# A change to a kernel

A Trainium2 kernel in raw Bass. Each change is traced through the code before it is run; then its result is given, and at the end why.

## The inputs

From the reference program:

~~~python
D_MODEL = 1024
BATCH = 1
SEQ = 256
DEPTH = 2
GRID_W = 64
CTX_LEN = 256
HEAD_DIM = 64
ROPE_THETA = 10000.0
EPS = 1e-6
NEG_INF = -1e30
Q_BLOCK = 128
POOL_GROUPS = 4
POOL_GROUP_DIM = 64
POOL_DIM = POOL_GROUPS * POOL_GROUP_DIM
POOL_WINDOWS = (2, 4, 8, 16)
B_Q_HEADS = 12
B_KV_HEADS = 4
D_IN_EVEN = POOL_DIM + (B_Q_HEADS + 2 * B_KV_HEADS) * HEAD_DIM
D_MIX_EVEN = POOL_DIM + B_Q_HEADS * HEAD_DIM
C_Q_HEADS = 16
C_KV_HEADS = 4
WINDOW = 128
D_IN_ODD = (C_Q_HEADS + 2 * C_KV_HEADS) * HEAD_DIM
D_MIX_ODD = C_Q_HEADS * HEAD_DIM
PEER_HEADS = 8
PEER_NKEYS = 128
PEER_N_EXPERTS = PEER_NKEYS * PEER_NKEYS
PEER_DKEY = 256
PEER_TOPK = 16
PEER_CHUNK = 128
N_EVEN = (DEPTH + 1) // 2
N_ODD = DEPTH // 2
kernel_name = "hybrid_pool_gqa_swa_peer_dit"
_drawn_inputs = setup_inputs
def setup_inputs(seed: int = 0) -> dict:
    key = jax.random.key(seed)
    ks = jax.random.split(key, 24)
    D = D_MODEL
    nrm = jax.random.normal
    f32 = jnp.float32
    return {
        "x": nrm(ks[0], (BATCH, SEQ, D), f32),
        "c": nrm(ks[1], (BATCH, D), f32),
        "ctx": nrm(ks[2], (BATCH, CTX_LEN, D), f32),
        "c_ctx": nrm(ks[3], (D,), f32),
        "ada_w": nrm(ks[4], (DEPTH, D, 6 * D), f32) * (0.5 * D ** -0.5),
        "ada_b": nrm(ks[5], (DEPTH, 6 * D), f32) * 0.02,
        "norm1_g": 1.0 + 0.05 * nrm(ks[6], (DEPTH, D), f32),
        "norm2_g": 1.0 + 0.05 * nrm(ks[7], (DEPTH, D), f32),
        "final_g": 1.0 + 0.05 * nrm(ks[8], (D,), f32),
        "e_w_in": nrm(ks[9], (N_EVEN, D, D_IN_EVEN), f32) * D ** -0.5,
        "e_q_norm_g": 1.0 + 0.05 * nrm(ks[10], (N_EVEN, HEAD_DIM), f32),
        "e_k_norm_g": 1.0 + 0.05 * nrm(ks[11], (N_EVEN, HEAD_DIM), f32),
        "e_pool_w": nrm(ks[12], (N_EVEN, POOL_GROUPS, POOL_GROUP_DIM, POOL_GROUP_DIM), f32) * POOL_GROUP_DIM ** -0.5,
        "e_pool_scale": 1.0 + 0.1 * nrm(ks[13], (N_EVEN, POOL_DIM), f32),
        "e_w_out": nrm(ks[14], (N_EVEN, D_MIX_EVEN, D), f32) * D_MIX_EVEN ** -0.5,
        "o_w_in": nrm(ks[15], (N_ODD, D, D_IN_ODD), f32) * D ** -0.5,
        "o_sink": nrm(ks[16], (N_ODD, C_Q_HEADS), f32) * 0.5,
        "o_w_out": nrm(ks[17], (N_ODD, D_MIX_ODD, D), f32) * D_MIX_ODD ** -0.5,
        "p_w_q": nrm(ks[18], (DEPTH, D, PEER_HEADS * PEER_DKEY), f32) * D ** -0.5,
        "p_keys1": nrm(ks[19], (DEPTH, PEER_NKEYS, PEER_DKEY // 2), f32) * (PEER_DKEY // 2) ** -0.5,
        "p_keys2": nrm(ks[20], (DEPTH, PEER_NKEYS, PEER_DKEY // 2), f32) * (PEER_DKEY // 2) ** -0.5,
        "p_u": nrm(ks[21], (DEPTH, PEER_N_EXPERTS, D), f32) * D ** -0.5,
        "p_v": nrm(ks[22], (DEPTH, PEER_N_EXPERTS, D), f32),
    }
def setup_inputs(seed=0):
    import zlib
    import numpy as np
    out = dict(_drawn_inputs(seed))
    spreads = {}
    factors = {'e_q_norm_g': 3.848, 'e_k_norm_g': 4.708, 'o_sink': 32.169}
    for name, (base, spread) in spreads.items():
        noise = np.random.default_rng([zlib.crc32(name.encode()), seed]).standard_normal(out[name].shape)
        drawn = base * np.exp(spread * noise) if base else spread * noise
        out[name] = jnp.asarray(drawn.astype(out[name].dtype))
    for name, factor in factors.items():
        out[name] = (out[name] * factor).astype(out[name].dtype)
    return out
~~~

## The kernel

This version passes the check below. Parts that the changes do not touch are left out, as marked.

~~~python
from contextlib import ExitStack
import concourse.bass as bass
from concourse import mybir
F32 = mybir.dt.float32
U32 = mybir.dt.uint32
I32 = mybir.dt.int32
ALU = mybir.AluOpType
ACT = mybir.ActivationFunctionType
AX = mybir.AxisListType
P = 128
# ... lines 11 to 17 stand in the diff
QOFF = (256, 0)
KOFF, VOFF, DIN = 1024, 1280, 1536
CW = 512
# ... lines 21 to 34 left out
SCALE = HD ** -0.5
LOWEST = -3.0e38
MASKED = -1e30 / SCALE
SH1, SC1, G1, SH2, SC2, G2 = range(6)
HALVES = 12
PAIR01 = 9
ORDER = ((2, 3, 0, 1), (0, 1))
ALONE = (False, True)
HEAD_FIRST = False
def units(l):
    return [(tt, h) for tt in range(2) for h in range(0, QH[l], 2)]
def att_close(l, st, lo, n, between):
    s = [("attA", l, st, lo), ("attA", l, st, lo + 1), ("attM", l, st, lo), ("attM", l, st, lo + 1), ("attR", l, st, lo)]
    for i in range(lo, n):
        s += [("attA", l, st, i + 2)] if i + 2 < n else []
        s += [("attB", l, st, i)]
        s += [("attC", l, st, i - 1)] if i > lo else []
        s += [("attM", l, st, i + 2)] if i + 2 < n else []
        s += [("attR", l, st, i + 1)] if i + 1 < n else []
        s += [("attV", l, st, i - 1)] if i > lo else []
        s += between.get(i, [])
    return s + [("attC", l, st, n - 1), ("attV", l, st, n - 1)]
def att_wide(f, l, st, start, lo, hi):
    for i in range(lo, hi):
        n = start + i - lo
        f.setdefault(n + 3, []).append(("attV", l, st, i))
        f.setdefault(n + 2, []).extend([("attR", l, st, i), ("attB", l, st, i), ("attC", l, st, i)])
        f.setdefault(n + 1, []).append(("attM", l, st, i))
        f.setdefault(n, []).append(("attA", l, st, i))
# ... lines 64 to 89 left out
def first_choice(l, tiles, then=()):
# ... lines 91 to 127 left out
def fills0():
# ... lines 129 to 206 left out
    put(f, 102, ("hT", 1, 1, (0,)))
    for n, c in zip((103, 105, 107), (2, 0, 1)):
        put(f, n, ("in", 1, c, (0,)))
# ... lines 210 to 224 stand in the diff
    return s + first_choice(1, first)
def fills1():
    first, second = (0,), (1,)
# ... lines 228 to 260 left out
    return f
SCHEDULE = front0() + gather_stages(0, fills0()) + front1() + gather_stages(1, fills1()) + [("normA", 1, 3, 1), ("normB", 1, 3, 1)]
AT = {s: i for i, s in enumerate(SCHEDULE)}
# ... lines 264 to 270 stand in the diff
    w = []
    for i, s in enumerate(SCHEDULE):
        k, n = s[0], []
        if k == "prep":
            n = [(("rows",), "act", i, 1), (("keys",), "act", i, 1)]
        elif k in ("ada", "in", "poolA", "poolB"):
            n = [(s, "act", i, len(s[3]) if k == "in" else 1)]
        elif k == "adaT":
            n = [(s, "dve", AT[("adaD",) + s[1:]], 1)]
        elif k == "hT":
            n = [(s + (jj,), "act", i, 1) for jj in range(2 * len(s[3]))]
        elif k == "tqk":
            n = [(s + (j,), "act", i, 1) for j in range(2 if s[3] == "q" else 1)]
# ... lines 284 to 292 stand in the diff
            n = [(s, "dve", AT[("outD",) + s[1:]], len(s[2]))]
        elif k == "score":
            n = [(s + (a, h), "act", i, 1) for a in "QR" for h in s[3]]
        elif k == "ixT":
            n = [(s, "dve", AT[("ixD",) + s[1:]], 1)]
# ... lines 298 to 305 left out
    banks, before, user, freed = {}, {}, {}, {b: (-1, b) for b in range(4)}
# ... lines 307 to 311 left out
        before[name] = sorted({user[x] for x in b if x in user}, key=str)
# ... lines 313 to 323 left out
LAST_USE = {first: last for last, first in KEPT.items()}
# ... lines 325 to 334 left out
    sums = [AT["experts", l, ORDER[l][0], 1, 0] for l in range(DEPTH)]
# ... lines 336 to 339 left out
        at, last = AT[name[:-1]], AT[LAST_USE.get(name[:-1], name[:-1])]
# ... lines 341 to 358 left out
class Count:
    def __init__(self, sem, names):
        self.sem, self.pos = sem, {n: i + 1 for i, n in enumerate(names)}
    def at(self, *name):
        return self.pos[name]
def program(nc, t):
# ... lines 365 to 367 left out
    with es:
        def sb(name, shape, dt=F32):
            return es.enter_context(nc.sbuf_tensor(name, shape, dt))
        def sem(name):
            return es.enter_context(nc.semaphore(name))
        X = sb("X", [P, 4, D])
        H = sb("H", [P, 4, D])
        HT = sb("HT", [P, KC, 4 * P])
        BC = sb("BC", [P, 5, D])
        SCR = sb("SCR", [P, 4096])
# ... lines 378 to 381 left out
        BCF = BC[:, 0:3, :].rearrange("p a b -> p (a b)")
        QKVL = BCF.rearrange("p (t n) -> p t n", t=2)
        QNC = BCF[:, 0:1536].rearrange("p (t n) -> p t n", t=2)
        UN = RING[:, 2, 0:512].rearrange("p (t n) -> p t n", t=2)
        KN = [r_.rearrange("p (t n) -> p t n", t=2) for r_ in (RING[:, 2, 512:1024], H[:, 0, 0:512])]
        VC = sb("VC", [P, 2, 256])
        KTS = [[r_.rearrange("p (c n) -> p c n", c=NKV) for r_ in rows]
               for rows in ((BC[:, 3, :], H[:, 1, :]), (H[:, 1, :], BC[:, 4, :]))]
        YT = [[r_.rearrange("p (c n) -> p c n", c=8) for r_ in rows]
              for rows in ((H[:, 0, :], SCR[:, 1024:2048], RING[:, 0, :], H[:, 0, :] if ALONE[0] else RING[:, 1, :]),
                           (H[:, 0, :], SCR[:, 3072:4096] if ALONE[1] else SCR[:, 0:1024]))]
        SC = SCR[:, :].rearrange("p (t s n) -> p t s n", t=2, s=16)
        PR = {(0, CTX): SCR[:, 2048:3072], (0, LAT): SCR[:, 0:1024], (1, LAT): SCR[:, 2048:4096]}
        PT = {(0, CTX): SCR[:, 3072:4096], (0, LAT): H[:, 3, :], (1, LAT): H[:, 2:4, :].rearrange("p a b -> p (a b)")}
# ... lines 396 to 401 stand in the diff
        OH3 = OHR[:, :].rearrange("p (k n) -> p k n", n=NCAND)
        OH = OH3.rearrange("p (h k) n -> p h k n", h=2)
        T2 = OHR[:, 0:1280]
        R1 = H[0:96, 0, 512:640]
        R2 = H[0:48, 0, 640:768]
        CT = sb("CT", [P, 144])
# ... lines 408 to 412 left out
        MOD = sb("MOD", [P, DEPTH, 48, 2])
# ... lines 414 to 416 left out
        PS = sb("PS", [P, 2])
        ident = sb("ident", [P, P])
        MK = sb("MK", [P, 2, P])
# ... lines 420 to 448 left out
        A = sb("A", [P, 2, TOPK])
        GA = sb("GA", [P, 2, TOPK])
        WT = sb("WT", [P, 2, TOPK])
        acc = es.enter_context(nc.psum_tensor("acc", [P, 2, D], F32))
        wk = es.enter_context(nc.psum_tensor("wk", [P, 4, 512], F32))
# ... lines 454 to 458 left out
        act_evac, dve_evac = sem("act_evac"), sem("dve_evac")
# ... lines 460 to 462 left out
        sumsq = Count(sem("sumsq"), norms)
        sqrted = Count(sem("sqrted"), norms)
        normed = Count(sem("normed"), [s[1:] for s in named("normB")])
        ropes = named("rope")
        hsumsq = Count(sem("hsumsq"), [s for s in ropes if s[4] == 0])
# ... lines 468 to 476 stand in the diff
        chosen = Count(sem("chosen"), topks)
        scores_used = Count(sem("scores_used"), topks)
        u_in = [sem(f"u_in{i}") for i in range(NU)]
        v_in = [sem(f"v_in{i}") for i in range(NV)]
        dotted, gelud, weighted, vsum, updated = (sem(n) for n in ("dotted", "gelud", "weighted", "vsum", "updated"))
        dch, ach = sem("dch"), sem("ach")
# ... lines 483 to 486 left out
        def evac(name):
            if name in act_count:
                return act_evac, act_count[name]
            if name in dve_count:
                return dve_evac, dve_count[name]
            return expd.sem, expd.at(*name[1:])
        def made(name):
            return product, work[name] + 1
# ... lines 495 to 506 stand in the diff
                return WR[:, slot, :, :]
            if slot in RSLOTS:
                r = 2 * RSLOTS.index(slot)
# ... lines 510 to 512 left out
            r = EARLY_ROWS[slot - WSLOTS]
            return RING[:, r:r + 2, :].rearrange("p a b -> p (a b)").rearrange("p (k n) -> p k n", k=KC // 2)
        def block_used(name):
            name = LAST_USE.get(name[:-1], name[:-1]) + name[-1:]
# ... lines 517 to 522 stand in the diff
            return next(s for s in named("hT") if s[1:3] == (l, which) and tile in s[3])
        def evicted_in(l, col, tile):
            return evac(next(s for s in named("in") if s[1:3] == (l, col // CW) and tile in s[3]))
        block = es.enter_context(nc.Block())
        @block.sync
        def _(sp):
# ... lines 529 to 534 left out
            for dst, src in rows:
                sp.dma_start(dst, src).then_inc(loaded["rows"], 16)
# ... lines 537 to 541 left out
            for i, name in enumerate(BLOCKS):
                slot, _, before = SLOTS[i]
                if i == 2:
                    sp.dma_start(X[:, 2:4, :], ctx_d[0].rearrange("(a p) d -> p a d", p=P)).then_inc(loaded["ctx"], 16)
# ... lines 546 to 637 left out
        def _(dve):
            last = [None, 0]
            def op(ins, s=None, value=None):
                if s is None:
                    last[1] += 1
                    ins.then_inc(dch, 1)
                    last[0] = (dch, last[1])
                else:
                    ins.then_inc(s, 1)
                    last[0] = (s, value)
            def after():
                dve.wait_ge(*last[0])
            def taken(ins, name):
                op(ins, *evac(name))
            def ready(name):
                dve.wait_ge(*made(name))
# ... lines 654 to 665 left out
            def dots(c, q):
                for s in range(4 * q, 4 * q + 4):
                    dve.wait_ge(u_in[s % NU], 16 * (2 * c + s // NU + 1))
                    nc.vector.scalar_tensor_tensor(out=U[:, s % NU, :], in0=U[:, s % NU, :], scalar=1.0,
                                                   in1=acc[:, 1, :], op0=ALU.mult, op1=ALU.mult,
                                                   accum_out=A[:, c % 2, s:s + 1]).then_inc(dotted, 1)
                last[0] = (dotted, c * TOPK + 4 * q + 4)
            def update(l, tile):
# ... lines 674 to 676 left out
                if n == 0:
                    dve.wait_ge(*evac(("bc", 0, CTX, G2, 1)))
                elif (l, tile) in ((0, 0), (1, 0)):
                    dve.wait_ge(*evac(("bc", l, LAT, G2, 1)))
                nc.vector.tensor_tensor(acc[:, 0, :], acc[:, 0, :], g2, ALU.mult).then_inc(updated, 1)
                dve.wait_ge(updated, 2 * n + 1)
                nc.vector.tensor_tensor(X[:, tile, :], X[:, tile, :], acc[:, 0, :], ALU.add).then_inc(updated, 1)
                last[0] = (updated, 2 * n + 2)
            def expand(out, rows, nh):
                return nc.vector.tensor_tensor(out.rearrange("p h (j k) -> p h j k", j=8),
                                               rows.unsqueeze(2).to_broadcast([P, nh, 8, TOPK]),
                                               M8[:, :].unsqueeze(1).unsqueeze(3).to_broadcast([P, nh, 8, TOPK]), ALU.mult)
            n0, n1 = ((2,) if ALONE[0] else (2, 3)), ((0,) if ALONE[1] else (0, 1))
            norm_after = {(0, 2, 2): ("hT", 0, 1, (2, 3), 3), (0, 2, 3): ("hT", 0, 1, (0, 1) if ALONE[0] else (2, 3), 3),
                          (0, 1, 0): ("hT", 0, 2, n0, 2 * len(n0) - 1), (0, 1, 1): ("hT", 0, 2, n0, 2 * len(n0) - 1),
# ... lines 692 to 698 stand in the diff
                if kind == "prep":
                    op(nc.vector.memset(EPT[:, :], EPS))
                    op(nc.vector.memset(SIL[:, :, :], 0.0))
# ... lines 702 to 708 left out
                    op(nc.vector.tensor_reduce(out=M8[:, :], in_=ident[:, :].rearrange("p (b j) -> p j b", j=8),
                                               axis=AX.X, op=ALU.add))
                    op(nc.vector.tensor_reduce(out=S16[:, :].rearrange("p (r g) -> p r g", r=4),
                                               in_=ident[:, :].rearrange("p (g r j) -> p r g j", g=4, r=4), axis=AX.X, op=ALU.add))
                    op(nc.vector.tensor_reduce(out=SEL[:, :], in_=ident[:, :].rearrange("p (g s) -> p s g", g=4)[:, 0:2, :],
                                               axis=AX.X, op=ALU.add))
# ... lines 715 to 733 left out
                elif kind == "adaD":
# ... lines 735 to 738 left out
                    bias = CT[:, 48 + 48 * l + 4 * k:48 + 48 * l + 4 * k + 4].unsqueeze(2).to_broadcast([P, 4, 2])
                    add = nc.vector.tensor_tensor(cols, bank(name)[:, 0:8].rearrange("p (k s) -> p k s", s=2), bias, ALU.add)
# ... lines 741 to 772 left out
                elif kind == "rope":
# ... lines 774 to 796 left out
                    if st == CTX:
                        dve.wait_ge(loaded["small"], 112)
                        (lo, hi, q), = groups
                        op(nc.vector.tensor_tensor(R, R, GN[:, q, :].unsqueeze(1).to_broadcast([P, nh, HD]), ALU.mult),
                           roped.sem, roped.at(l, tile, which))
# ... lines 802 to 811 left out
                    else:
# ... lines 813 to 818 left out
                        op(nc.vector.tensor_tensor(R, R, a2, ALU.add), roped.sem, roped.at(l, tile, which))
                elif kind == "attM":
# ... lines 821 to 826 left out
                    op(nc.vector.tensor_reduce(out=m[:, 0, :], in_=att_scores(name), axis=AX.X, op=ALU.max))
                    after()
                    if l == 0:
                        op(nc.vector.tensor_scalar(m[:, 1, :], m[:, 0, :], -SCALE, None, ALU.mult),
# ... lines 831 to 846 stand in the diff
                    op(nc.vector.reciprocal(m[:, 2, :], m[:, 2, :]))
                    after()
                    p = probs(PR, l, st, i)
                    for hh in range(2):
# ... lines 851 to 853 left out
                    op(ins, scaled.sem, scaled.at(l, st, i))
                elif kind == "attV":
                    _, l, st, i = s
# ... lines 857 to 863 stand in the diff
                    dve.wait_ge(*evac(("bc", l, tiles[0] // 2, G1, 1)))
                    ready(name)
                    cols = slice(b * CW, (b + 1) * CW)
                    for a in range(len(tiles)):
# ... lines 868 to 874 left out
                elif kind == "topk":
                    _, l, tile, heads, part = s
                    name = s[:4]
                    tt, nh = tile % 2, len(heads)
# ... lines 879 to 883 left out
                    if part == 0:
                        dve.wait_ge(*evac(score_of(l, tile, heads[-1])))
                        topk16([(TV[:, side, h % 2, :], TI[:, side, h % 2, :], SC[:, tt, 2 * h + side, :])
                                for h in heads for side in range(2)])
                        op(nc.vector.tensor_scalar(TF[:, 0, hs, :], TI[:, 0, hs, :], float(NKEYS), float(l * NEXP), ALU.mult, ALU.add),
                           scores_used.sem, scores_used.at(*name))
# ... lines 890 to 950 left out
        def _(act):
            def taken(ins, name):
                ins.then_inc(act_evac, 1)
            def ready(name):
                act.wait_ge(*made(name))
            for s in SCHEDULE:
# ... lines 957 to 972 left out
                elif kind == "hT":
# ... lines 974 to 977 left out
                    for jj in range(2 * len(tiles)):
# ... lines 979 to 981 left out
                        for c in range(each):
                            j = each * jj + c
                            ins = nc.scalar.activation(HT[:, j, tiles[0] * P:tiles[0] * P + n], bank(name)[:, c * n:c * n + n], ACT.Identity,
                                                       bias=MOD[:, l, shift * 8 + j, st:st + 1],
                                                       scale=MOD[:, l, scale * 8 + j, st:st + 1])
                        taken(ins, name)
                elif kind == "in":
                    _, l, c, tiles = s
# ... lines 990 to 995 left out
                    for a, tile in enumerate(tiles):
                        tt = tile % 2
# ... lines 998 to 1008 left out
                elif kind == "poolB":
# ... lines 1010 to 1012 left out
                    for tt in range(2):
                        ins = nc.scalar.activation(YT[0][2 * st + tt][o:o + 64, g // 2, :], bank(s)[o:o + 64, tt * P:tt * P + P], ACT.Copy,
                                                   scale=PS[o:o + 64, g // 2:g // 2 + 1])
                    taken(ins, s)
                elif kind == "rope" and s[4] == 0:
                    act.wait_ge(hsumsq.sem, hsumsq.at(*s))
                    nh = {"qk": 16, "q": 12, "k": 4}[s[3]]
                    nc.scalar.activation(HS[:, 0:nh], HS[:, 0:nh], ACT.Sqrt, bias=EPT[:, :], scale=1.0 / HD).then_inc(hsqrt.sem, 1)
                elif kind == "tqk":
                    _, l, tile, which = s
                    cols = slice(tile * P, tile * P + P)
                    if (l, tile // 2) == (1, CTX):
                        act.wait_ge(updated, 4)
                    for j in range(2 if which == "q" else 1):
                        ready(s + (j,))
                        n = min(4, QH[l] // 2 - 4 * j) if which == "q" else NKV
                        dst = HT[:, 4 * j:4 * j + n, cols] if which == "q" else KTS[l][tile // 2][:, :, (tile % 2) * P:(tile % 2) * P + P]
                        taken(nc.scalar.activation(dst, bank(s + (j,))[:, 0:n * P].rearrange("p (c n) -> p c n", c=n), ACT.Copy), s + (j,))
                elif kind == "attM":
# ... lines 1032 to 1056 stand in the diff
                    if (l, v) == (1, G2):
                        act.wait_ge(updated, 8)
                    if (l, st, v) == (0, LAT, G1):
                        act.wait_ge(*evac(("out", 0, (3,) if ALONE[0] else (2, 3), D // CW - 1)))
                    if (l, v) == (1, G1):
                        act.wait_ge(*evac(("out", 0, (0, 1), D // CW - 1)))
# ... lines 1063 to 1065 left out
                elif kind == "score":
                    _, l, tiles, heads = s
# ... lines 1068 to 1073 left out
                    for h in heads:
                        ready(s + ("R", h))
                        if was:
                            act.wait_ge(scores_used.sem, max(scores_used.at(*choice(was[0], x, h)) for x in was[1:]))
                        taken(nc.scalar.activation(SC[:, t0:t0 + n, 2 * h:2 * h + 2, :],
                                                   bank(s + ("R", h))[:, 0:2 * n * P].rearrange("p (a s n) -> p a s n", a=n, s=2), ACT.Copy), s + ("R", h))
                elif kind == "topk" and s[4] == 2:
                    act.wait_ge(shifted.sem, shifted.at(*s[:4]))
                    sv = SV[:, s[3][0] % 2:s[3][-1] % 2 + 1, :]
                    nc.scalar.activation(sv, sv, ACT.Exp).then_inc(texp.sem, 1)
# ... lines 1084 to 1091 left out
        def _(pe):
            n_work = [0]
            def begin(name):
                i = work[name]
                assert i == n_work[0], (name, WORK[n_work[0]])
                n_work[0] += 1
                for b in BEFORE[name]:
                    pe.wait_ge(*evac(b))
                return bank(name) if BANKS[name] else None
            def done(ins):
                ins.then_inc(product, 1)
# ... lines 1103 to 1106 left out
            def tr(out, in_, k=P):
                return nc.tensor.transpose(out, in_, ident[0:k, 0:k])
# ... lines 1109 to 1124 left out
            for s in SCHEDULE:
# ... lines 1126 to 1158 left out
                elif kind == "hT":
                    _, l, which, tiles = s
# ... lines 1161 to 1170 left out
                elif kind == "in":
                    _, l, c, tiles = s
                    pe.wait_ge(*evac(turned_in(l, 1, tiles[-1]) + (2 * len(turned_in(l, 1, tiles[-1])[3]) - 1,)))
# ... lines 1174 to 1183 left out
                elif kind == "tqk":
                    _, l, tile, which = s
                    st, tt = tile // 2, tile % 2
                    if (l, st) == (1, CTX):
                        pe.wait_ge(*evicted_in(l, KOFF, tile))
                    else:
                        pe.wait_ge(roped.sem, roped.at(l, tile, "qk" if (l, tile, "qk") in roped.pos else which))
                    for j in range(2 if which == "q" else 1):
                        o = begin(s + (j,))
                        for i in range(4 * j, min(4 * j + 4, QH[l] // 2)) if which == "q" else range(NKV):
# ... lines 1194 to 1197 left out
                            else:
                                src = QKVL[:, tt, KOFF + i * HD:KOFF + (i + 1) * HD] if st == LAT else KN[l][:, tt, i * HD:(i + 1) * HD]
                                for q0 in (0, 64):
                                    ins = nc.tensor.matmul(o[q0:q0 + 64, cols], src, ident[:, :], start=True, stop=True)
                        done(ins)
                elif kind == "attA":
# ... lines 1204 to 1223 stand in the diff
                    done(ins)
                elif kind == "attB":
# ... lines 1226 to 1264 stand in the diff
                    q0 = 64 * (g % 2)
                    pe.wait_ge(loaded["pm"], 16 if st == CTX else 32)
                    pe.wait_ge(*evicted_in(0, 0, 2 * st))
                    o = begin(s)
# ... lines 1269 to 1272 left out
                elif kind == "poolB":
                    _, st, g = s
                    q0 = 64 * (g % 2)
                    pe.wait_ge(loaded["small"], 112)
                    pe.wait_ge(*evac(("poolA", st, g)))
                    o = begin(s)
                    done(nc.tensor.matmul(o[q0:q0 + 64, 0:256], PW[q0:q0 + 64, g // 2, :], PL[st][q0:q0 + 64, g // 2, :], start=True, stop=True))
                elif kind == "bc":
                    _, l, st, v = s
                    pe.wait_ge(*evac(("adaT", l, 2 * v + 1)))
                    for hf in range(2):
                        o = begin(s + (hf,))
                        for i in range(4):
                            j = 4 * hf + i
                            ins = nc.tensor.matmul(o[:, i * P:i * P + P], MOD[:, l, v * 8 + j, st:st + 1].to_broadcast([P, P]), ident[:, :],
                                                   start=True, stop=True)
                        done(ins)
# ... lines 1290 to 1296 stand in the diff
                    for jh in range(2):
                        w = weights(s + (jh,))
                        for a, tile in enumerate(tiles):
# ... lines 1300 to 1305 left out
                elif kind == "score":
                    _, l, tiles, heads = s
                    n = len(tiles) * P
                    pe.wait_ge(*evac(turned_in(l, 2, tiles[-1]) + (2 * len(turned_in(l, 2, tiles[-1])[3]) - 1,)))
# ... lines 1310 to 1318 left out
                    for h in heads:
                        pe.wait_ge(*evac(s + ("Q", h)))
# ... lines 1321 to 1327 left out
                elif kind == "ixT":
                    _, l, tile, heads = s
                    pe.wait_ge(chosen.sem, chosen.at("topk", l, tile, heads))
# ... lines 1331 to 1366 left out
    for axis, coord in enumerate((pos // grid_w, pos % grid_w)):
# ... lines 1368 to 1397 left out
~~~

## The check

Each version is built for the chip and then run in the instruction-level simulator with its race detector on. The run must end, and the outputs must be finite and agree with the reference within bounds. A version can fail by a data race, a semaphore race, a deadlock, NaN or inf, wrong values, a read of memory that it has not written, or a refusal by the build. The simulator fills memory that was never written with NaN and refuses most reads of bytes that still belong to an earlier tile.

## Change 1, to the kernel above

~~~diff
--- before.py
+++ after.py
@@ -11,7 +11,7 @@
 D = 1024
 KC = D // P
 DEPTH = 2
-LAT, CTX = 0, 1
+LAT, CTX, PART = 0, 1, 2
 HD = 64
 NKV = 4
 QH = (12, 16)
@@ -210,15 +210,16 @@
     put(f, 110, ("rope", 1, 0, "qk", 1))
     put(f, 111, ("rope", 1, 0, "qk", 2))
     put(f, 113, ("tqk", 1, 0, "q"), ("tqk", 1, 0, "k"))
+    att_wide(f, 1, PART, 114, 0, 8)
     return f
 def front1():
     lat, second = (0, 1), (1,)
     first = (0,) if ALONE[1] else lat
     s = [("normA", 1, 1, 1), ("ada", 1, 4), ("ada", 1, 5), ("normB", 1, 1, 1), ("hT", 1, 1, second), ("adaT", 1, 4), ("adaT", 1, 5),
          ("in", 1, 2, second), ("adaD", 1, 4), ("adaD", 1, 5), ("ada", 1, 6), ("rope", 1, 1, "k", 1), ("rope", 1, 1, "k", 2), ("tqk", 1, 1, "k")]
-    att = att_close(1, LAT, 0, 8, {1: [("ada", 1, 7)], 2: [("adaT", 1, 7), ("adaD", 1, 7)]})
-    n = att.index(("attR", 1, LAT, 0)) + 1
-    s += att[:n] + [("adaT", 1, 6), ("adaD", 1, 6), ("bc", 1, LAT, G1)] + att[n:]
+    s += [("restA", 0), ("restM", 0), ("restA", 1), ("restM", 1), ("adaT", 1, 6), ("adaD", 1, 6), ("bc", 1, LAT, G1), ("ada", 1, 7)]
+    s += [("restR", 0), ("restB", 0), ("restR", 1), ("restC", 0), ("restB", 1), ("restV", 0), ("restC", 1), ("restV", 1)]
+    s += [("adaT", 1, 7), ("adaD", 1, 7)]
     s += [("out", 1, first, 0), ("outD", 1, first, 0), ("out", 1, first, 1), ("outD", 1, first, 1),
           ("normA", 1, 2, 0), ("ada", 1, 8), ("ada", 1, 9), ("adaT", 1, 8), ("normB", 1, 2, 0), ("adaD", 1, 8),
           ("hT", 1, 2, first), ("adaT", 1, 9), ("adaD", 1, 9)]
@@ -264,7 +265,7 @@
 def named(*kinds):
     return [s for s in SCHEDULE if s[0] in kinds]
 def wide(l, st, i):
-    return (l, st) == (0, LAT) or (ALONE[l] and units(l)[i][0] == 1)
+    return st != CTX
 def chunk0(l, t):
     return 32 * l + PH * ORDER[l].index(t)
 def work_order():
@@ -284,9 +285,15 @@
         elif k == "attA":
             n = [(s, "exp", AT[("attM",) + s[1:]], PAIR01 if wide(*s[1:]) else 0)]
         elif k == "attB":
-            n = [(s + (hh,), "act", i, 1) for hh in range(2)] if s[2] == LAT and wide(*s[1:]) else [(s + (0,), "act", i, 1 if s[2] == CTX else PAIR01)]
+            n = [(s + (hh,), "act", i, 1) for hh in range(2 if wide(*s[1:]) else 1)]
         elif k == "attC":
             n = [(s, "dve", AT[("attV",) + s[1:]], 1)]
+        elif k == "restA":
+            n = [(s, "exp", AT["restM", s[1]], 0)]
+        elif k == "restB":
+            n = [(s + (b,), "act", i, 1) for b in range(2)]
+        elif k == "restC":
+            n = [(s, "dve", AT["restV", s[1]], 1)]
         elif k == "bc":
             n = [(s + (hf,), "act", i, 1) for hf in range(2)]
         elif k == "out":
@@ -396,6 +403,11 @@
         PR, PT = [{k: v.rearrange("p (r h n) -> p r h n", h=2, n=256 if k[1] == CTX else 512) for k, v in b.items()} for b in (PR, PT)]
         PM = SCR[:, 0:2048].rearrange("p (i g n) -> p i g n", i=2, g=4)
         PL = [r_.rearrange("p (g n) -> p g n", g=2) for r_ in (H[:, 2, 512:1024], RING[:, 9, 0:512])]
+        PR[1, PART], PT[1, PART] = PR[1, LAT], PT[1, LAT]
+        YP = SCR[:, 0:1024]
+        M1, L1, MN, AL, SN, RN = (SCR[:, 1024 + 16 * k:1040 + 16 * k] for k in range(6))
+        P2 = SCR[:, 2048:4096].rearrange("p (h n) -> p h n", h=16)
+        PT2 = H[:, 2:4, :].rearrange("p a b -> p (a b)").rearrange("p (h n) -> p h n", h=16)
         CG = H[:, 2, 0:512].rearrange("p (t q c n) -> p t q c n", t=2, q=2, c=2)
         PW = sb("PW", [P, 2, HD])
         OHR = sb("OHR", [P, 2 * TOPK * NCAND])
@@ -468,9 +480,10 @@
         hsqrt = Count(sem("hsqrt"), [s for s in ropes if s[4] == 0])
         rope_end = {(s[1], s[2], s[3]): s[4] for s in ropes}
         roped = Count(sem("roped"), [s[1:4] for s in ropes if s[4] == rope_end[s[1:4]]])
-        maxed = Count(sem("maxed"), [s[1:] for s in named("attM")])
-        expd = Count(sem("expd"), [s[1:] for s in named("attM")])
-        scaled = Count(sem("scaled"), [s[1:] for s in named("attR")])
+        maxed = Count(sem("maxed"), [s[1:] for s in named("attM", "restM")])
+        expd = Count(sem("expd"), [s[1:] for s in named("attM", "restM")])
+        scaled = Count(sem("scaled"), [s[1:] for s in named("attR", "restR")])
+        rescaled = Count(sem("rescaled"), [s[1:] for s in named("restR")])
         topks = [s[:4] for s in named("topk") if s[4] == 0]
         shifted = Count(sem("shifted"), topks)
         texp = Count(sem("texp"), topks)
@@ -495,12 +508,12 @@
         def bank(name, n=0):
             return wk[:, BANKS[name][n], :]
         def probs(buffers, l, st, i):
-            return buffers[l, st][:, 0 if st == LAT and wide(l, st, i) else i % 2, :, :]
+            return buffers[l, st][:, 0 if wide(l, st, i) else i % 2, :, :]
         def att_scores(name):
             l, st, i = name[1:]
             if wide(l, st, i):
-                return wk[:, 0:2, 0:256 if st == CTX else 512]
-            return acc[:, i % 2, :].rearrange("p (h n) -> p h n", h=2)[:, :, 0:256 if st == CTX else 512]
+                return wk[:, 0:2, 0:384 if st == PART else 512]
+            return acc[:, i % 2, :].rearrange("p (h n) -> p h n", h=2)[:, :, 0:256]
         blk = {n: i for i, n in enumerate(BLOCKS)}
         def slot_rows(slot):
             if slot < WSLOTS:
@@ -517,6 +530,13 @@
             if name[-1] == 0 and name[0] != "score":
                 return first_half, [b for b in BLOCKS if b[-1] == 0 and b[0] != "score"].index(name) + 1
             return made(name[:-1] + (("Q", name[3][-1]) if name[0] == "score" else ()))
+        def rest_scores(a, h):
+            c = (h % 2 * 4 + h % 8 // 2) * P
+            return acc[:, a, c:c + P]
+        def attended(l, st, tiles):
+            if (l, tiles) == (1, (0,)):
+                return "restC", 1
+            return "attC", l, st, max(i for i, (tt, _) in enumerate(units(l)) if 2 * st + tt in tiles)
         def score_of(l, tile, h):
             return next(s + ("R", h) for s in named("score") if s[1] == l and tile in s[2] and h in s[3])
         def turned_in(l, which, tile):
@@ -692,7 +712,7 @@
                           (0, 2, 0): ("attC", 0, LAT, 11), (0, 2, 1): ("attC", 0, LAT, 11),
                           (1, 1, 2): ("hT", 0, 2, (0, 1), 3), (1, 1, 3): ("hT", 0, 2, (0, 1), 3),
                           (1, 1, 0): ("hT", 1, 1, (2, 3), 3), (1, 1, 1): ("hT", 1, 1, (2, 3), 3),
-                          (1, 2, 0): ("attC", 1, LAT, 8 * len(n1) - 1), (1, 2, 1): ("attC", 1, LAT, 8 * len(n1) - 1),
+                          (1, 2, 0): ("restC", 1), (1, 2, 1): ("attC", 1, LAT, 15),
                           (1, 3, 0): ("attC", 1, LAT, 15), (1, 3, 1): ("hT", 1, 2, (1,) if ALONE[1] else n1, 1 if ALONE[1] else 3)}
             for s in SCHEDULE:
                 kind = s[0]
@@ -831,16 +851,21 @@
                            maxed.sem, maxed.at(l, st, i))
                     else:
                         sink = SK[:, h:h + 2]
-                        op(nc.vector.scalar_tensor_tensor(out=m[:, 0, :], in0=m[:, 0, :], scalar=SCALE, in1=sink,
+                        top = M1[:, h:h + 2] if st == PART else m[:, 0, :]
+                        op(nc.vector.scalar_tensor_tensor(out=top, in0=m[:, 0, :], scalar=SCALE, in1=sink,
                                                           op0=ALU.mult, op1=ALU.max))
                         after()
-                        op(nc.vector.tensor_tensor(m[:, 3, :], sink, m[:, 0, :], ALU.subtract))
-                        op(nc.vector.tensor_scalar(m[:, 1, :], m[:, 0, :], -1.0, None, ALU.mult),
+                        op(nc.vector.tensor_tensor(m[:, 3, :], sink, top, ALU.subtract))
+                        op(nc.vector.tensor_scalar(m[:, 1, :], top, -1.0, None, ALU.mult),
                            maxed.sem, maxed.at(l, st, i))
                 elif kind == "attR":
                     _, l, st, i = s
                     m = STM[:, i % 4, :, :]
                     dve.wait_ge(expd.sem, expd.at(l, st, i))
+                    if st == PART:
+                        h = units(l)[i][1]
+                        op(nc.vector.tensor_tensor(L1[:, h:h + 2], m[:, 2, :], m[:, 3, :], ALU.add), scaled.sem, scaled.at(l, st, i))
+                        continue
                     if l == 1:
                         op(nc.vector.tensor_tensor(m[:, 2, :], m[:, 2, :], m[:, 3, :], ALU.add))
                         after()
@@ -857,7 +882,41 @@
                     tt, h = units(l)[i]
                     name = ("attC", l, st, i)
                     ready(name)
-                    taken(nc.vector.tensor_copy(YT[l][2 * st + tt][:, (2 if l == 0 else 0) + h // 2, :], bank(name)[:, 0:P]), name)
+                    out = YP[:, h * HD:(h + 2) * HD] if st == PART else YT[l][2 * st + tt][:, (2 if l == 0 else 0) + h // 2, :]
+                    taken(nc.vector.tensor_copy(out, bank(name)[:, 0:P]), name)
+                elif kind == "restM":
+                    _, a = s
+                    h8 = slice(8 * a, 8 * a + 8)
+                    ready(("restA", a))
+                    op(nc.vector.tensor_reduce(out=RN[:, h8].rearrange("p (k e) -> p e k", e=2),
+                                               in_=acc[:, a, :].rearrange("p (e k n) -> p e k n", e=2, k=4), axis=AX.X, op=ALU.max))
+                    after()
+                    op(nc.vector.scalar_tensor_tensor(out=MN[:, h8], in0=RN[:, h8], scalar=SCALE, in1=M1[:, h8], op0=ALU.mult, op1=ALU.max))
+                    after()
+                    op(nc.vector.tensor_tensor(AL[:, h8], M1[:, h8], MN[:, h8], ALU.subtract))
+                    op(nc.vector.tensor_scalar(RN[:, h8], MN[:, h8], -1.0, None, ALU.mult), maxed.sem, maxed.at(a))
+                elif kind == "restR":
+                    _, a = s
+                    h8 = slice(8 * a, 8 * a + 8)
+                    dve.wait_ge(expd.sem, expd.at(a))
+                    op(nc.vector.tensor_tensor(L1[:, h8], L1[:, h8], AL[:, h8], ALU.mult))
+                    after()
+                    op(nc.vector.tensor_tensor(L1[:, h8], L1[:, h8], SN[:, h8], ALU.add))
+                    after()
+                    op(nc.vector.reciprocal(L1[:, h8], L1[:, h8]))
+                    after()
+                    op(nc.vector.tensor_tensor(P2[:, h8, :], P2[:, h8, :], L1[:, h8].unsqueeze(2).to_broadcast([P, 8, P]), ALU.mult),
+                       scaled.sem, scaled.at(a))
+                    op(nc.vector.tensor_tensor(AL[:, h8], AL[:, h8], L1[:, h8], ALU.mult))
+                    after()
+                    yp = YP[:, a * 512:a * 512 + 512].rearrange("p (h n) -> p h n", h=8)
+                    op(nc.vector.tensor_tensor(yp, yp, AL[:, h8].unsqueeze(2).to_broadcast([P, 8, HD]), ALU.mult),
+                       rescaled.sem, rescaled.at(a))
+                elif kind == "restV":
+                    _, a = s
+                    name = ("restC", a)
+                    ready(name)
+                    taken(nc.vector.tensor_copy(YT[1][0][:, 4 * a:4 * a + 4, :], bank(name).rearrange("p (c n) -> p c n", c=4)), name)
                 elif kind == "outD":
                     _, l, tiles, b = s
                     name = ("out",) + s[1:]
@@ -1032,25 +1091,39 @@
                     _, l, st, i = s
                     name = ("attA", l, st, i)
                     m = STM[:, i % 4, :, :]
-                    if (l, i) == (1, 0):
+                    if (st, i) == (PART, 0):
                         act.wait_ge(scores_used.sem, scores_used.at(*choice(0, 1, 7)))
                     act.wait_ge(maxed.sem, maxed.at(l, st, i))
                     if l == 1:
                         nc.scalar.activation(m[:, 3, :], m[:, 3, :], ACT.Exp).then_inc(ach, 1)
                     for hh in range(2):
-                        ins = nc.scalar.activation(probs(PR, l, st, i)[:, hh, :], att_scores(name)[:, hh, :], ACT.Exp,
+                        ins = nc.scalar.activation(probs(PR, l, st, i)[:, hh, 0:384 if st == PART else None], att_scores(name)[:, hh, :], ACT.Exp,
                                                    bias=m[:, 1, hh:hh + 1], scale=SCALE, accum_out=m[:, 2, hh:hh + 1])
                     ins.then_inc(expd.sem, 1)
                 elif kind == "attB":
                     _, l, st, i = s
-                    if st == LAT and wide(l, st, i):
+                    if wide(l, st, i):
+                        n = 384 if st == PART else 512
                         for hh in range(2):
                             ready(s + (hh,))
-                            taken(nc.scalar.activation(probs(PT, l, st, i)[:, hh, :], bank(s + (hh,)), ACT.Copy), s + (hh,))
+                            taken(nc.scalar.activation(probs(PT, l, st, i)[:, hh, 0:n], bank(s + (hh,))[:, 0:n], ACT.Copy), s + (hh,))
                     else:
                         ready(s + (0,))
-                        src = bank(s + (0,)).rearrange("p (h n) -> p h n", h=2) if st == CTX else wk[:, 0:2, :]
-                        taken(nc.scalar.activation(probs(PT, l, st, i), src, ACT.Copy), s + (0,))
+                        taken(nc.scalar.activation(probs(PT, l, st, i), bank(s + (0,)).rearrange("p (h n) -> p h n", h=2), ACT.Copy), s + (0,))
+                elif kind == "restM":
+                    _, a = s
+                    act.wait_ge(maxed.sem, maxed.at(a))
+                    nc.scalar.activation(AL[:, 8 * a:8 * a + 8], AL[:, 8 * a:8 * a + 8], ACT.Exp).then_inc(ach, 1)
+                    for h in range(8 * a, 8 * a + 8):
+                        ins = nc.scalar.activation(P2[:, h, :], rest_scores(a, h), ACT.Exp, bias=RN[:, h:h + 1], scale=SCALE,
+                                                   accum_out=SN[:, h:h + 1])
+                    ins.then_inc(expd.sem, 1)
+                elif kind == "restB":
+                    _, a = s
+                    for b in range(2):
+                        ready(s + (b,))
+                        h0 = 8 * a + 4 * b
+                        taken(nc.scalar.activation(PT2[:, h0:h0 + 4, :], bank(s + (b,)).rearrange("p (h n) -> p h n", h=4), ACT.Copy), s + (b,))
                 elif kind == "bc":
                     _, l, st, v = s
                     dst = G1B if v == G1 else G2B[st]
@@ -1204,20 +1277,21 @@
                     _, l, st, i = s
                     tt, h = units(l)[i]
                     group = QH[l] // NKV
-                    pe.wait_ge(*evac(("tqk", l, 2 * st + tt, "q", 1)))
-                    for tile in (2, 3) if st == CTX else (0, 1, 2, 3):
-                        pe.wait_ge(*evac(("tqk", l, tile, "k", 0)))
+                    tile = tt if st == PART else 2 * st + tt
+                    pe.wait_ge(*evac(("tqk", l, tile, "q", 1)))
+                    for k_tile in {CTX: (2, 3), LAT: (0, 1, 2, 3), PART: (0, 2, 3)}[st]:
+                        pe.wait_ge(*evac(("tqk", l, k_tile, "k", 0)))
                     begin(s)
                     if not wide(l, st, i) and i >= 2:
                         pe.wait_ge(*evac(s[:3] + (i - 2,)))
                     o = att_scores(s)
-                    for k0, stk in (((256, CTX), (0, LAT)) if st == LAT else ((0, CTX),)):
+                    for k0, stk, nk in {CTX: ((0, CTX, 256),), LAT: ((256, CTX, 256), (0, LAT, 256)), PART: ((0, CTX, 256), (256, LAT, 128))}[st]:
                         for hh in range(2):
                             q0 = 64 * hh
-                            ins = nc.tensor.matmul(o[:, hh, k0:k0 + 256], HT[q0:q0 + 64, h // 2, (2 * st + tt) * P:(2 * st + tt + 1) * P],
-                                                   KTS[l][stk][q0:q0 + 64, (h + hh) // group, :], start=True,
-                                                   stop=not (l == 1 and stk == LAT))
-                    if l == 1:
+                            ins = nc.tensor.matmul(o[:, hh, k0:k0 + nk], HT[q0:q0 + 64, h // 2, tile * P:(tile + 1) * P],
+                                                   KTS[l][stk][q0:q0 + 64, (h + hh) // group, 0:nk], start=True,
+                                                   stop=not (l == 1 and st == stk == LAT))
+                    if (l, st) == (1, LAT):
                         m0 = P * (1 - tt)
                         for hh in range(2):
                             ins = nc.tensor.matmul(o[:, hh, m0:m0 + P], ident[:, :], MK[:, tt, :], start=False, stop=True)
@@ -1226,39 +1300,71 @@
                     _, l, st, i = s
                     pe.wait_ge(scaled.sem, scaled.at(l, st, i))
                     p = probs(PR, l, st, i)
-                    nkc = 4 if st == LAT else 2
-                    each = st == LAT and wide(l, st, i)
-                    if not each:
-                        o = begin(s + (0,))
-                        o = o.rearrange("p (h n) -> p h n", h=2) if st == CTX else wk[:, 0:2, :]
                     for hh in range(2):
-                        if each:
+                        if hh == 0 or wide(l, st, i):
                             o = begin(s + (hh,))
-                        for kc in range(nkc):
-                            ins = tr(o[:, kc * P:kc * P + P] if each else o[:, hh, kc * P:kc * P + P], p[:, hh, kc * P:kc * P + P])
-                        if each:
+                        for kc in range({CTX: 2, LAT: 4, PART: 3}[st]):
+                            k0 = kc * P if wide(l, st, i) else (2 * hh + kc) * P
+                            ins = tr(o[:, k0:k0 + P], p[:, hh, kc * P:kc * P + P])
+                        if hh == 1 or wide(l, st, i):
                             done(ins)
-                    if not each:
-                        done(ins)
                 elif kind == "attC":
                     _, l, st, i = s
                     tt, h = units(l)[i]
                     group = QH[l] // NKV
                     p = probs(PT, l, st, i)
-                    pe.wait_ge(*evac(("attB", l, st, i, 1 if st == LAT and wide(l, st, i) else 0)))
+                    pe.wait_ge(*evac(("attB", l, st, i, 1 if wide(l, st, i) else 0)))
                     pe.wait_ge(*evicted_in(l, VOFF, 2))
-                    for tile in range(2) if st == LAT else ():
+                    for tile in {CTX: (), LAT: (0, 1), PART: (0,)}[st]:
                         pe.wait_ge(*evicted_in(l, VOFF, tile))
                     o = begin(s)
-                    nkc = 4 if st == LAT else 2
-                    for kc in range(nkc):
+                    ctx_keys = [VC[:, a, :] for a in range(2)]
+                    lat_keys = [QKVL[:, a, VOFF:VOFF + 256] for a in range(2)]
+                    chunks = {CTX: ctx_keys, LAT: lat_keys + ctx_keys, PART: ctx_keys + lat_keys[0:1]}[st]
+                    order = [(kc, hh) for hh in range(2) for kc in range(3)] if st == PART else [(kc, hh) for kc in range(len(chunks)) for hh in range(2)]
+                    for kc, hh in order:
+                        v, q0, kv = chunks[kc], 64 * hh, (h + hh) // group
+                        v_h, p_h = v[:, kv * HD:(kv + 1) * HD], p[:, hh, kc * P:kc * P + P]
+                        if st == PART:
+                            ins = nc.tensor.matmul(o[:, q0:q0 + 64], p_h, v_h, start=(kc == 0), stop=(kc == len(chunks) - 1))
+                        else:
+                            ins = nc.tensor.matmul(o[q0:q0 + 64, 0:P], v_h, p_h, start=(kc == 0), stop=(kc == len(chunks) - 1))
+                    done(ins)
+                elif kind == "restA":
+                    _, a = s
+                    pe.wait_ge(updated, 8)
+                    begin(s)
+                    for b in range(2):
+                        nc.tensor.matmul(acc[:, a, b * 512:b * 512 + 512], ident[:, :], MK[:, 0, :].unsqueeze(1).to_broadcast([P, 4, P]),
+                                         start=True, stop=False)
+                    pe.wait_ge(*evac(("tqk", 1, 1, "k", 0)))
+                    for h in range(8 * a, 8 * a + 8):
+                        q0 = 64 * (h % 2)
+                        ins = nc.tensor.matmul(rest_scores(a, h), HT[q0:q0 + 64, h // 2, 0:P],
+                                               KTS[1][LAT][q0:q0 + 64, h // (QH[1] // NKV), P:2 * P], start=False, stop=(h % 8 >= 6))
+                    done(ins)
+                elif kind == "restB":
+                    _, a = s
+                    pe.wait_ge(scaled.sem, scaled.at(a))
+                    for b in range(2):
+                        o = begin(s + (b,))
+                        for k in range(4):
+                            ins = tr(o[:, k * P:k * P + P], P2[:, 8 * a + 4 * b + k, :])
+                        done(ins)
+                elif kind == "restC":
+                    _, a = s
+                    pe.wait_ge(*evac(("restB", a, 1)))
+                    pe.wait_ge(rescaled.sem, rescaled.at(a))
+                    pe.wait_ge(*evicted_in(1, VOFF, 1))
+                    o = begin(s)
+                    for u in range(4):
+                        y = o[:, u * P:u * P + P]
                         for hh in range(2):
-                            q0 = 64 * hh
-                            kv = (h + hh) // group
-                            v = QKVL[:, kc, VOFF + kv * HD:VOFF + (kv + 1) * HD] if st == LAT and kc < 2 else \
-                                VC[:, kc % 2, kv * HD:(kv + 1) * HD]
-                            ins = nc.tensor.matmul(o[q0:q0 + 64, 0:P], v, p[:, hh, kc * P:kc * P + P],
-                                                   start=(kc == 0), stop=(kc == nkc - 1))
+                            h = 8 * a + 2 * u + hh
+                            kv = h // (QH[1] // NKV)
+                            nc.tensor.matmul(y[64 * hh:64 * hh + 64, :], QKVL[:, 1, VOFF + kv * HD:VOFF + (kv + 1) * HD], PT2[:, h, :],
+                                             start=True, stop=False)
+                        ins = nc.tensor.matmul(y, YP[:, (4 * a + u) * P:(4 * a + u + 1) * P], ident[:, :], start=False, stop=True)
                     done(ins)
                 elif kind == "poolA":
                     _, st, g = s
@@ -1290,7 +1396,7 @@
                 elif kind == "out":
                     _, l, tiles, b = s
                     st = tiles[0] // 2
-                    pe.wait_ge(*evac(("attC", l, st, max(i for i, (tt, _) in enumerate(units(l)) if 2 * st + tt in tiles))))
+                    pe.wait_ge(*evac(attended(l, st, tiles)))
                     if l == 0:
                         pe.wait_ge(*evac(("poolB", st, 3)))
                     begin(s)
~~~

### Trace

1. Hunks, in order.
- Constant `PART = 2`.
- `fills0`: `att_wide(f, 1, PART, 114, 0, 8)` puts attA, attM, attR/attB/attC and attV of units 0..7 at positions 114..124.
- `front1`: `att_close` is replaced by the rest stages, with a = 0, 1.
- `wide` becomes `st != CTX`.
- `work_order`: attB names; restA (0 banks), restB (two names, one bank each), restC (one bank).
- New views: `YP`, `M1..RN`, `P2` in `SCR`; `PT2` in `H[:, 2:4]`; PART aliases of `PR`, `PT`.
- `maxed`, `expd`, `scaled` gain rest names; new semaphore `rescaled`.
- `probs`, `att_scores` (384 columns); `rest_scores` in `acc`; `attended`; `norm_after`.
- DVE: attM, attR, attV for PART; restM, restR, restV.
- ACT: attM wait and slices, attB, restM, restB.
- PE: attA, attB, attC, restA, restB, restC, the wait of `out`.

2. Names and counts. `evac(("restA", a))` falls to `expd.at(a)`; the `expd` names are `s[1:] = (a,)`, so the key exists. The `front1` order gives restM 0, 1 and restR 0, 1 the same order on DVE and ACT as in the `Count` lists. `rescaled` counts 1, 2. Is a layer-0 CTX unit affected by `wide`? The old term `ALONE[0]` is False, so the value is unchanged, and `k0 = (2*hh + kc)*P` gives 0, 128, 256, 384, the old `(h n)` layout. `attended(1, 0, (0,))` returns `("restC", 1)`, a "dve" name, counted at restV 1.

3. Layout of `SCR`. `YP` is 0:1024, `M1..RN` 1024:1120, `PR[1, PART]` with r = 0 is 2048:3072, `P2` is 2048:4096, `YT[1][1]` is 3072:4096. `SC` covers all of it: tt = 0 is 0:2048, tt = 1 is 2048:4096. ACT's first exp waits `scores_used.at(*choice(0, 1, 7))`, which covers `PR`. `M1`, `L1` and `YP` are written by DVE, the engine that reads `SC` in topk; those reads precede `scores_used`. The first `M1` write (position 115) comes before ACT's wait, and the position of the last layer-0 topk is left out. The definition of `was`, on which the `score` stage's wait before rewriting `SC` depends, is also left out.

4. PART pipeline, by position. In `att_wide`, unit i+1's attM is at n+2 and is appended after attR, attB, attC of unit i. Does ACT's exp of unit i+1 overwrite `PR` while PE still transposes unit i? On ACT, attB(i) runs `ready(s + (hh,))` before attM(i+1), so the transposes are complete. Does the copy into `PT` for unit i+1 pass attC(i)'s read? It waits for the product of attB(i+1), issued after attC(i), and the Trainium skill, "PSUM — Partial Sum Buffer", states that matmuls start and complete in program order. attR for PART increments `scaled` after waiting on `expd`, so `pe.wait_ge(scaled...)` still covers the exp. Each closes on its wait.

5. PART attA and attC flags. attA: `k0, nk` = (0, 256), (256, 128), all `start=True, stop=True`, hh = 0 in bank 0 and hh = 1 in bank 1; nothing accumulates. attC: `order` runs hh = 0, kc = 0, 1, 2 into `o[:, 0:64]`, then hh = 1 into `o[:, 64:128]`. The second `start` clears bits only after the first group is finished, and the data stay. Output is [query, head dim], copied to `YP[:, h*64:(h+2)*64]`; unit 7 has h = 14 and ends at 1024.

6. restA. `begin` has no bank to wait for; the guard is `pe.wait_ge(updated, 8)`: four layer-0 updates, two increments each, so both uses of `acc[:, 0, :]` are over. `acc[:, 1, :]` is read by `dots`, which precede the last update on DVE. The mask matmuls fill one bank each, 512 columns, `start=True`, bits set. `rest_scores`: h = 0 gives c = 0, h = 1 gives 512, h = 6 gives 384, h = 7 gives 896, h = 8 gives 0 in `acc[:, 1]`. Even heads (rows 0:64) land in bank 0 and odd heads (rows 64:128) in bank 1, so within one a two row tiles never share a bank. `stop` at h % 8 = 6, 7 is the last write per bank. The query `HT[..., 0:P]` was waited for by attA PART on the same engine. Whether `hT(1, 1, (1,))` touches only columns 128:256: the printed slice `tiles[0]*P` says so.

7. restM. `in_` is "(e k n)", column e*512 + k*128; `out` "(k e)" is head 2k + e, matching `c`. `MN = max(RN*SCALE, M1)`, `AL = M1 - MN`, then `RN = -MN` with `maxed`. `AL`'s instruction increments `dch`, and ACT waits only for `maxed` on the next one; DVE's queue is strict FIFO per the same page. `RN` is rewritten two instructions after its read, with `after()` between. DVE reads of `M1` follow many earlier `after()` waits. Is there a bank collision in `acc`? ACT waits `maxed.at(a)`, DVE waits `ready(("restA", a))`, and a = 0, 1 use different banks.

8. `P2` and `PT2` reuse. ACT writes `P2[:, 0:8]` over `PR` after its own `ready` on attB(7). `PT2[:, 0:8]` overlaps `PT` r = 0; the copy waits on restB's product, issued after attC(7). restC 0 reads `PT2[0:8]` while restB 1 writes `PT2[8:16]`: disjoint. Later attM (1, LAT, 8) rewrites `PR` after ACT's `ready` on restB 1.

9. restR arithmetic. `L1 = L1*AL + SN`, reciprocal, `P2 *= 1/L`, `AL *= 1/L`, `YP *= AL`. The sink term enters through `m[:, 3, :]` relative to `M1` and is rescaled with it. `exp(AL)` precedes the `expd` increment on ACT. `AL *= L1` reads `L1` after the `after()` that follows the reciprocal. The `YP` write of attV(7) is covered by later `dch` waits. This is the exact merged softmax; masked scores give exp = 0, with `MN` finite from `M1`.

10. restC flags, u = 0: hh = 0 clears bits on quadrants 0-1 and writes columns 0:128; hh = 1 does so on quadrants 2-3. The third matmul, `start=False`, covers all 128 partitions with bits set and adds `YP` transposed: chunk 4a + u holds heads 8a + 2u and 8a + 2u + 1, the partition order of `y`. u = 1 clears bits, not data, after u = 0 is closed. Whether the builder or simulator accepts a full-height matmul continuing two half-height groups: the Trainium skill does not say.

11. `YT[1][0] = H[:, 0, :]` overlaps `KN[1]`, read by the CTX tqk; restV waits on restC, later on PE. normA(1, 2, 0) waits `("restC", 1)` by `norm_after`; its use is left out.

12. Banks. PART attA takes the pair 0, 1 inside layer-0 gather stages; the allocator and neighbouring fills are left out. `BEFORE` waits point to evacuations placed earlier in the schedule as far as the positions 114..124 show.

13. Weighing. No fault follows from the printed lines; open points include the `SCR` hand-over in step 3 and the bank allocation in step 12, both unprinted. The riskiest new access is restA writing `acc`, closed by `pe.wait_ge(updated, 8)`. The forecast is a pass.

Verdict before the run: it passes the check (chance of passing: 66 in 100).

### Result

The version passed the check. It also gave the right result on a Trainium2 chip.

## Why change 1 passed

A near version failed with a data race:

~~~text
PsumBankConflict: PSUM bank conflict (core 0): PE WRITE(acc) and the earlier PE WRITE(acc) both use PSUM bank 0, partitions 0-31, and nothing orders them: the earlier instruction is PE instruction #2617 and engine PE is only synchronized with PE instructions through #2614. PSUM collision: two Tensor Engine matmuls from different row tiles (stationary operands at SBUF partitions 0 and 64, tiling mode 64x128) write the same PSUM bank quadrant (partitions 0-127 and 0-127) without ordering. The PE array runs different row tiles of one tiling mode concurrently; on trn2 this is NRT error 1004 (PSUM_COLLISION) at 4 or more fp32 columns per matmul and silently wrong sums at 1-2 columns.
[cut]
~~~

From that version to this one:

~~~diff
--- before.py
+++ after.py
@@ -531,4 +531,7 @@
                 return first_half, [b for b in BLOCKS if b[-1] == 0 and b[0] != "score"].index(name) + 1
             return made(name[:-1] + (("Q", name[3][-1]) if name[0] == "score" else ()))
+        def rest_scores(a, h):
+            c = (h % 2 * 4 + h % 8 // 2) * P
+            return acc[:, a, c:c + P]
         def attended(l, st, tiles):
             if (l, tiles) == (1, (0,)):
@@ -886,5 +889,6 @@
                     h8 = slice(8 * a, 8 * a + 8)
                     ready(("restA", a))
-                    op(nc.vector.tensor_reduce(out=RN[:, h8], in_=acc[:, a, :].rearrange("p (h n) -> p h n", h=8), axis=AX.X, op=ALU.max))
+                    op(nc.vector.tensor_reduce(out=RN[:, h8].rearrange("p (k e) -> p e k", e=2),
+                                               in_=acc[:, a, :].rearrange("p (e k n) -> p e k n", e=2, k=4), axis=AX.X, op=ALU.max))
                     after()
                     op(nc.vector.scalar_tensor_tensor(out=MN[:, h8], in0=RN[:, h8], scalar=SCALE, in1=M1[:, h8], op0=ALU.mult, op1=ALU.max))
@@ -1112,5 +1116,5 @@
                     nc.scalar.activation(AL[:, 8 * a:8 * a + 8], AL[:, 8 * a:8 * a + 8], ACT.Exp).then_inc(ach, 1)
                     for h in range(8 * a, 8 * a + 8):
-                        ins = nc.scalar.activation(P2[:, h, :], acc[:, a, (h % 8) * P:(h % 8 + 1) * P], ACT.Exp, bias=RN[:, h:h + 1], scale=SCALE,
+                        ins = nc.scalar.activation(P2[:, h, :], rest_scores(a, h), ACT.Exp, bias=RN[:, h:h + 1], scale=SCALE,
                                                    accum_out=SN[:, h:h + 1])
                     ins.then_inc(expd.sem, 1)
@@ -1337,6 +1341,6 @@
                     for h in range(8 * a, 8 * a + 8):
                         q0 = 64 * (h % 2)
-                        ins = nc.tensor.matmul(acc[:, a, (h % 8) * P:(h % 8 + 1) * P], HT[q0:q0 + 64, h // 2, 0:P],
-                                               KTS[1][LAT][q0:q0 + 64, h // (QH[1] // NKV), P:2 * P], start=False, stop=True)
+                        ins = nc.tensor.matmul(rest_scores(a, h), HT[q0:q0 + 64, h // 2, 0:P],
+                                               KTS[1][LAT][q0:q0 + 64, h // (QH[1] // NKV), P:2 * P], start=False, stop=(h % 8 >= 6))
                     done(ins)
                 elif kind == "restB":
~~~

The tightest place is restA. Each score matmul takes its stationary operand from `HT[q0:q0 + 64, h // 2, 0:P]` with `q0 = 64 * (h % 2)`, so consecutive heads come from different row tiles, at SBUF partitions 0 and 64.

The near version wrote to `acc[:, a, (h % 8) * P:(h % 8 + 1) * P]`. Heads 0 to 3 then fill columns 0:512 of `acc[:, 0]`, bank 0, from both row tiles with no wait between them. The message reports two PE writes of `acc` in bank 0, tiling mode 64x128, #2617 unordered. It names no head; the pair is likely heads 0 and 1.

The rule comes from the Trainium skill, "PSUM — Partial Sum Buffer": different row tiles must not access one bank at the same time, and software has to keep them apart. The message agrees.

`c = (h % 2 * 4 + h % 8 // 2) * P` in `rest_scores` closes it: even heads get columns 0, 128, 256, 384 and odd heads 512, 640, 768, 896, one row tile per bank. ACT's exp reads through the same function, and the reduce into `RN` through "(k e)" puts each maximum at head 2k + e. `stop=(h % 8 >= 6)` marks each bank's last write.

The trace in hindsight. Step 6 decided it: it ran `rest_scores` and found even heads in one bank and odd heads in the other, the property the near version lacked. Step 7 matched the reduce layout to it. Steps 3, 11 and 12 rested on left-out lines: the `SCR` hand-over, the use of `norm_after` and the bank allocation. The race detector reported no race in them, and the chip run gave the right result. Step 10's doubt is settled: the build and the simulator accept the full-height matmul continuing two half-height groups.

To carry over. When a change packs the outputs of 64-row matmuls into PSUM and the stationary operand alternates between SBUF partitions 0 and 64, compute the bank and quadrants of each output and check that no bank quadrant receives unordered writes from both row tiles of one tiling mode. Then check that every reader uses the same column map.
